# A change to a kernel

A Trainium2 kernel in Tile. Each change is traced through the code before it is run; then its result is given, and at the end why.

## The inputs

From the reference program:

~~~python
D_MODEL = 2048
BATCH = 1
SEQ = 512
DEPTH = 1
DEC_BATCH = 8
DEC_SEQ = 1
PAST_LEN = 4096
PAGE_SIZE = 128
MIX_WIDTH = D_MODEL
DN_WIDTH = MIX_WIDTH // 2
DN_HEADS = 8
DN_HEAD_DIM = DN_WIDTH // DN_HEADS
CONV_W = 4
CHUNK = 64
POOL_WIDTH = MIX_WIDTH - DN_WIDTH
POOL_WINDOWS = (2, 4, 8, 16)
N_POOL_GROUPS = len(POOL_WINDOWS)
POOL_GROUP = POOL_WIDTH // N_POOL_GROUPS
POOL_BUF = max(POOL_WINDOWS) - 1
D_FF = -(-8 * D_MODEL // (3 * 256)) * 256
IN_COLS = 4 * DN_WIDTH + 2 * DN_HEADS + POOL_WIDTH
EPS = 1e-6
kernel_name = "hymba_gdn_pool_decoder_step"
_drawn_inputs = setup_inputs
def setup_inputs(seed: int = 0) -> dict:
    key = jax.random.key(seed)
    ks = jax.random.split(key, 20)
    f32 = jnp.float32
    def nrm(k, shape, scale):
        return jax.random.normal(k, shape, f32) * scale
    x_prompt = nrm(ks[0], (BATCH, SEQ, D_MODEL), 1.0)
    x_sample = nrm(ks[1], (DEC_BATCH, DEC_SEQ, D_MODEL), 1.0)
    state_delta = nrm(ks[2], (DEPTH, DEC_BATCH, DN_HEADS, DN_HEAD_DIM, DN_HEAD_DIM), DN_HEAD_DIM ** -0.5)
    state_conv = nrm(ks[3], (DEPTH, DEC_BATCH, CONV_W - 1, 3 * DN_WIDTH), 1.0)
    state_pool = nrm(ks[4], (DEPTH, DEC_BATCH, POOL_BUF, POOL_WIDTH), 1.0)
    norm_mix = 1.0 + nrm(ks[5], (DEPTH, D_MODEL), 0.02)
    w_in = nrm(ks[6], (DEPTH, D_MODEL, IN_COLS), D_MODEL ** -0.5)
    conv_w = nrm(ks[7], (DEPTH, CONV_W, 3 * DN_WIDTH), CONV_W ** -0.5)
    a_log = jnp.log(jax.random.uniform(ks[8], (DEPTH, DN_HEADS), f32, 1.0, 16.0))
    dt = jnp.exp(jax.random.uniform(ks[9], (DEPTH, DN_HEADS), f32, math.log(1e-3), math.log(1e-1)))
    dt_bias = dt + jnp.log(-jnp.expm1(-dt))
    dn_norm = 1.0 + nrm(ks[10], (DEPTH, DN_HEAD_DIM), 0.02)
    w_pool = nrm(ks[11], (DEPTH, N_POOL_GROUPS, POOL_GROUP, POOL_GROUP), POOL_GROUP ** -0.5)
    pool_scale = 1.0 + nrm(ks[12], (DEPTH, POOL_WIDTH), 0.1)
    w_out = nrm(ks[13], (DEPTH, MIX_WIDTH, D_MODEL), (2 * DEPTH * MIX_WIDTH) ** -0.5)
    norm_ffn = 1.0 + nrm(ks[14], (DEPTH, D_MODEL), 0.02)
    w_gate_up = nrm(ks[15], (DEPTH, D_MODEL, 2 * D_FF), D_MODEL ** -0.5)
    w_down = nrm(ks[16], (DEPTH, D_FF, D_MODEL), (2 * DEPTH * D_FF) ** -0.5)
    norm_final = 1.0 + nrm(ks[17], (D_MODEL,), 0.02)
    return {"x_prompt": x_prompt, "x_sample": x_sample,
            "state_delta": state_delta, "state_conv": state_conv, "state_pool": state_pool,
            "norm_mix": norm_mix, "w_in": w_in, "conv_w": conv_w, "a_log": a_log,
            "dt_bias": dt_bias, "dn_norm": dn_norm, "w_pool": w_pool, "pool_scale": pool_scale,
            "w_out": w_out, "norm_ffn": norm_ffn, "w_gate_up": w_gate_up, "w_down": w_down,
            "norm_final": norm_final}
def setup_inputs(seed=0):
    import zlib
    import numpy as np
    out = dict(_drawn_inputs(seed))
    spreads = {}
    factors = {'dn_norm': 8.0, 'norm_ffn': 5.457, 'norm_final': 2.816}
    for name, (base, spread) in spreads.items():
        noise = np.random.default_rng([zlib.crc32(name.encode()), seed]).standard_normal(out[name].shape)
        drawn = base * np.exp(spread * noise) if base else spread * noise
        out[name] = __import__('jax').numpy.asarray(drawn.astype(out[name].dtype))
    for name, factor in factors.items():
        out[name] = (out[name] * factor).astype(out[name].dtype)
    return out
~~~

## The kernel

This version passes the check below. Parts that the changes do not touch are left out, as marked.

~~~python
from contextlib import ExitStack
import concourse.bass as bass
import concourse.tile as tile
from concourse import mybir
from concourse._compat import with_exitstack
from concourse.masks import make_identity
F32 = mybir.dt.float32
F32R = mybir.dt.float32r
I32 = mybir.dt.int32
AF = mybir.ActivationFunctionType
ALU = mybir.AluOpType
AX = mybir.AxisListType
PSUM = bass.MemoryType.PSUM
DRAM = bass.MemoryType.DRAM
P = 128
D = 2048
KT = D // P
NB = 8
SEQ = 512
NTOK = NB + SEQ
H = 8
NCH = 4
# ... lines 23 to 26 left out
CHUNKS = ((0, 264), (264, 520))
HALF = NTOK // 2
FP = FT // 2
SIZES = (7, 7, 8)
HG = 8
# ... lines 32 to 35 left out
SKEW = 3
AHEAD = 2000
class Weave:
    def __init__(self):
        self.tracks, self.wait, self.now = ([], []), [0, 0], 0
    def add(self, task, track=0, delay=0):
        self.tracks[track].append((task, self.now + delay))
    def step(self):
        self.now += 1
        for i, tasks in enumerate(self.tracks):
            self.wait[i] -= 1
            while tasks and self.wait[i] <= 0 and self.now >= tasks[0][1]:
# ... lines 48 to 52 left out
    def finish(self, track):
        while self.tracks[track]:
            self.step()
@with_exitstack
def decoder_kernel(ctx, tc, x_prompt, x_sample, state_delta, state_conv, state_pool, norm_mix, w_in,
# ... lines 58 to 61 left out
    te, act, dve, pool, sp = nc.tensor, nc.scalar, nc.vector, nc.gpsimd, nc.sync
    const = ctx.enter_context(tc.tile_pool(name="const", bufs=1))
    dram = ctx.enter_context(tc.tile_pool(name="dram", bufs=1, space=DRAM))
    ps_mm = ctx.enter_context(tc.tile_pool(name="ps_mm", bufs=3, space=PSUM))
    ps_dn = ctx.enter_context(tc.tile_pool(name="ps_dn", bufs=5, space=PSUM))
    wpl = ctx.enter_context(tc.tile_pool(name="wpl", bufs=3))
    xs_ = ExitStack()
    xpl = xs_.enter_context(tc.tile_pool(name="xpl", bufs=1))
    mpl = ctx.enter_context(tc.tile_pool(name="mpl", bufs=1, side="right"))
    c1s = ExitStack()
    c1 = c1s.enter_context(tc.tile_pool(name="c1", bufs=1, side="right"))
    def pst():
        return ps_dn.tile([P, 512], F32, tag="dn", name="dn")
# ... lines 75 to 101 left out
    xh = xpl.tile([P, KT, NTOK], F32R, name="xh")
    xl = xpl.tile([P, KT, NTOK], F32R, name="xl")
    mixa = mpl.tile([P, 8, NTOK], F32, name="mixa")
    mixb = mpl.tile([P, 8, NTOK], F32, name="mixb")
    mix = [mixa[:, k, :] for k in range(8)] + [mixb[:, k, :] for k in range(8)]
    xhk = [xh[:, k, :] for k in range(KT)]
    xlk = [xl[:, k, :] for k in range(KT)]
    xs_d = dram.tile([KT, P, NTOK], F32, name="xs_d")
    h_d = dram.tile([KT, P, NTOK], F32, name="h_d")
    a_d = dram.tile([FP, P, 8, HALF], F32, name="a_d")
    weave = Weave()
    def granule(view, k0, n, mcols, parts=None):
        raw = wpl.tile([P, HG * P], F32, tag="raw", name="raw")
        hi = wpl.tile([P, HG * P], F32R, tag="hi", name="hi")
        lo = wpl.tile([P, HG * P], F32R, tag="lo", name="lo")
        f = n * mcols
        def load():
            sp.dma_start(raw[:, :f].rearrange("p (k c) -> p k c", k=n), view[:, k0:k0 + n, :])
        def cut(eng):
            if eng is act:
                act.copy(hi[:, :f], raw[:, :f])
            else:
                dve.tensor_tensor(lo[:, :f], raw[:, :f], hi[:, :f].bitcast(F32), op=ALU.subtract)
        if parts is None:
            with tc.high_priority(offset=AHEAD):
                load()
                cut(act)
                cut(dve)
        else:
            parts.append((load, cut))
        return (hi[:, :f].rearrange("p (k c) -> p k c", k=n),
                lo[:, :f].rearrange("p (k c) -> p k c", k=n))
    def weights(view, K, parts=None):
        ng = -(-K // HG)
        sizes = [K // ng + (1 if i < K % ng else 0) for i in range(ng)]
        out = []
        k0 = 0
        for n in sizes:
            hi, lo = granule(view, k0, n, P, parts)
            for j in range(n):
                out.append((hi[:, j, :], lo[:, j, :]))
            k0 += n
        return out
    def accumulators():
        return [ps_mm.tile([P, c1 - c0], F32, tag="mm", name="mm") for c0, c1 in CHUNKS]
    def step(acc, w, hi, lo, ci, k):
        c0, c1 = CHUNKS[ci]
        wh, wl = w[k]
        te.matmul(acc[ci], wh, hi[k][:, c0:c1], start=(k == 0), stop=False)
        te.matmul(acc[ci], wh, lo[k][:, c0:c1], start=False, stop=False)
        te.matmul(acc[ci], wl, hi[k][:, c0:c1], start=False, stop=(k == len(w) - 1))
    def product(w, hi, lo, evict, acc=None, done=0, skew=SKEW):
        K = len(w)
        acc = acc or accumulators()
        def finish(ci):
            with tc.high_priority(offset=AHEAD):
                evict(ci, *CHUNKS[ci], acc[ci])
        for i in range(K + skew):
            if i < K:
                if i >= done:
                    step(acc, w, hi, lo, 0, i)
                if i == K - 1:
                    finish(0)
            if i >= skew:
                step(acc, w, hi, lo, 1, i - skew)
                if i < K + skew - 1:
                    weave.step()
        finish(1)
        weave.step()
# ... lines 171 to 176 stand in the diff
    def rsqrt_wide(r, v, t):
        act.activation(t, v, AF.Sqrt)
        dve.reciprocal(r, t)
        dve.tensor_tensor(t, v, r, op=ALU.mult)
        dve.tensor_tensor(t, t, r, op=ALU.mult)
        dve.tensor_scalar(t, t, -0.5, 1.5, op0=ALU.mult, op1=ALU.add)
        dve.tensor_tensor(r, r, t, op=ALU.mult)
    def win_view(c0):
        return w_in[0].rearrange("(k p) c -> p k c", p=P)[:, :, c0:c0 + P]
    prm = const.tile([P, 160], F32, name="prm")
    wba_raw = c1.tile([P, KT, 16], F32, name="wba_raw")
# ... lines 188 to 193 left out
    def nffn(k):
        return prm[:, 112 + k:113 + k]
# ... lines 196 to 200 left out
    with tc.tile_pool(name="ph0", bufs=2) as ph0, tc.high_priority(offset=10 * AHEAD), tc.manual_schedule():
        pr1 = ph0.tile([P, P], F32, name="pr1", bufs=1)
        pr2 = ph0.tile([32, P], F32, name="pr2", bufs=1)
        ss0 = ph0.tile([P, 10], F32, name="ss0", bufs=1)
        rs0 = ph0.tile([P, 8], F32, name="rs0", bufs=1)
        rb = ph0.tile([P, NTOK], F32, name="rb", bufs=1)
        sel = ph0.tile([P, NB], F32, name="sel", bufs=1)
        xts = [ph0.tile([P, D if ti else P], F32, name=f"xt{ti}", bufs=1) for ti in range(5)]
        def span(ti):
            return slice(NB + P * (ti - 1), NB + P * ti) if ti else slice(0, NB)
        def square_sums(ti, eng, cols=slice(0, D), j=0):
            src, out = xts[ti][:, cols], ss0[:, 2 * ti + j:2 * ti + j + 1]
            sq = ph0.tile([P, D], mybir.dt.bfloat16, name=f"sq{j}", bufs=1)[:, :src.shape[1]]
            if eng is act:
                act.activation(sq, src, AF.Square, accum_out=out)
            else:
                dve.scalar_tensor_tensor(sq, src, 1.0, src, op0=ALU.mult, op1=ALU.mult, accum_out=out)
# ... lines 218 to 268 left out
        for load, cut in parts[:3]:
# ... lines 270 to 291 left out
        def spill(kg):
            half, r = (mixa, mixb)[kg // 2], slice(4 * (kg % 2), 4 * (kg % 2) + 4)
# ... lines 294 to 322 left out
        for half in range(2):
# ... lines 324 to 353 left out
        for half in range(2):
# ... lines 355 to 424 left out
    HB = H * NB
    u_d = dram.tile([HB, P], F32, name="u_d")
    kns = const.tile([P, H, NB], F32, name="kns")
    sgb = const.tile([P, 2, H, NB], F32, name="sgb")
    with ExitStack() as p1:
# ... lines 430 to 432 left out
        def d1tile(tag, shape, name, dtype=F32):
# ... lines 434 to 452 left out
            bas = d1tile("s0", [32, NTOK], "bas")
# ... lines 454 to 540 left out
        def load_rows(rows, tags):
            out = []
            r0 = 0
# ... lines 544 to 566 left out
        def states():
# ... lines 568 to 614 left out
        def qkv_tile(sec, h, out, w=None, acc=None, done=0):
# ... lines 616 to 618 left out
            def evict(ci, c0, c1, acc):
                if ci == 0:
                    act.copy(ext[:, 3:3 + 256], acc[:, NB:264])
                    act.copy(ccs[:, :, t], acc[:, 0:NB])
                else:
                    act.copy(ext[:, 3 + 256:3 + 512], acc)
# ... lines 625 to 648 left out
        def keys(h):
            kT, nn = mixb[:, h % 4, 0:SEQ], mixb[:, 4 + h % 4, 0:SEQ]
            kd = kds[h] = d1tile("kd", [P, SEQ], "kd")
            _, dm = decay(h)
# ... lines 653 to 658 left out
            ss = d1tile("ss", [P, NCH], "ss")
# ... lines 660 to 700 left out
        def delta(h, qT, vT):
# ... lines 702 to 717 left out
            ss = d1tile("ss", [P, NCH], "ss")
# ... lines 719 to 749 left out
            S = None
            for c in range(NCH):
# ... lines 752 to 768 left out
                S2 = d1tile("S", [P, P], "S")
# ... lines 770 to 775 left out
                S = S2
# ... lines 777 to 796 left out
        def sample_norms():
# ... lines 798 to 807 left out
            sq = take(192).rearrange("p (a h b) -> p a h b", a=3, h=H)
# ... lines 809 to 823 left out
        def sample_product(h):
            pk = pst()
            for hf in range(2):
                s0 = d1tile("uu", [P, 4, P], "s0")
# ... lines 828 to 833 left out
        def sample_out():
# ... lines 835 to 838 left out
            ks, qs, t1, us = take(HB), take(HB), take(HB), take(HB)
            eg = sgb[:, 0].rearrange("p h b -> p (h b)")
# ... lines 841 to 881 left out
        def z_tile(h):
            w = weights(win_view(3072 + h * P), KT)
            def evict(ci, c0, c1, acc):
                act.activation(mix[h][:, c0:c1], acc, AF.Silu)
            product(w, xhk, xlk, evict)
        wpv = w_pool[0].rearrange("g (k p) c -> p g k c", p=P)
        def pool_tile(t, operands):
# ... lines 889 to 891 left out
            pe0 = d1tile("s0", [P, 528], "pe0")
            pool.memset(pe0[:, 0:15], 0.0)
            def evict(ci, c0, c1, acc):
                if ci == 0:
                    act.copy(pe0[:, 15:15 + 256], acc[:, NB:264])
                    act.copy(pcs[:, :, t], acc[:, 0:NB])
                else:
                    act.copy(pe0[:, 15 + 256:15 + 512], acc)
# ... lines 900 to 918 left out
        def pool_mix(gi, dh, dl):
            hi, lo = granule(wpv[:, gi], 0, 2, 256)
            yield 1
            for mo in range(2):
                w = [(hi[:, k, mo * P:(mo + 1) * P], lo[:, k, mo * P:(mo + 1) * P]) for k in range(2)]
                m = 8 + 2 * gi + mo
                for ci, (c0, c1) in enumerate(CHUNKS):
                    acc = {ci: pst()[:, :c1 - c0]}
# ... lines 927 to 931 left out
        def pool_out():
# ... lines 933 to 938 left out
            yield 1
# ... lines 940 to 943 left out
            sp.dma_start(np_prompt[0, 0].rearrange("j (t p) -> (j t) p", p=P), st[:120, :])
        def qv_tiles(h):
            utf = utfs[h % 2].rearrange("p a c j -> p (a c) j")
            for q in range(4):
                r = slice(32 * q, 32 * q + 32)
                sp.dma_start(utf[r, :, r], ud_d[h, q].rearrange("a c s j -> s (a c) j"))
            qT = d1tile("s0", [P, SEQ], "qT")
# ... lines 951 to 955 left out
        for b in range(2):
            for h in range(4 * b, 4 * b + 4):
                qkv_tile(1, h, mixb[:, h % 4, 0:SEQ],
                         *{0: (w_first, acc_first, KT), 1: (w_second, acc_second, 8)}.get(h, ()))
                if h == 0:
                    weave.add(states())
# ... lines 962 to 974 left out
        def operands(t):
            gi = t // 2
            if gi not in splits:
                tags = ("ext", "ext") if gi == 3 else (("aq", "vs"), ("qts", "xt_"))[gi % 2]
                dh = [d1tile(x, [P, NTOK], "dh", F32R) for x in tags]
                dl = [d1tile("kd", [P, NTOK], "dl", F32R) for _ in range(2)]
                splits[gi] = dh, dl
            return splits[gi][0][t % 2], splits[gi][1][t % 2]
        for t in (6, 7, 4, 5, 2, 3, 0, 1):
            pool_tile(t, operands)
            if t % 2:
                weave.add(pool_mix(t // 2, *splits[t // 2]), 1, 12 if t > 1 else 7)
        weave.add(pool_out(), 0, 3)
# ... lines 988 to 994 stand in the diff
            if i == 14:
# ... lines 996 to 1001 stand in the diff
                step(acc_out, w, his, los, 1, i - SKEW)
            weave.step()
    c1s.close()
    def stacked(name, bufs=1, side="left"):
        stack = ExitStack()
        return stack, stack.enter_context(tc.tile_pool(name=name, bufs=bufs, side=side, reuse_waits="tile"))
# ... lines 1008 to 1062 stand in the diff
    FIRST = ("M1", "M2", "M4", "M7", "M6", "M5", "M3")
    STEADY = ("M1", "M4", "M7", "M6", "M5", "M2", "M3")
    fb = mixb.rearrange("p k c -> p (k c)")
    quarters = mixa[:, 0:4, :].rearrange("p k c -> p (k c)").rearrange("p (q c) -> p q c", q=8)
    rows = [mix[m] for m in (4, 5, 10, 11, 12, 13, 14, 15)]
    def load_raw(src, t=None):
        if t is None:
            t = wpl.tile([P, HG * P], F32, tag="raw", name="raw")
        t = t[:, :src.shape[1] * P]
        sp.dma_start(t.rearrange("p (k c) -> p k c", c=P), src)
        return t
    def cut_raw(raw, pool_=wpl):
        n = raw.shape[1]
        hi = pool_.tile([P, HG * P], F32R, tag="hi", name="hi")[:, :n]
        lo = pool_.tile([P, HG * P], F32R, tag="lo", name="lo")[:, :n]
        act.copy(hi, raw)
        dve.tensor_tensor(lo, raw, hi.bitcast(F32), op=ALU.subtract)
        return [x.rearrange("p (k c) -> p k c", c=P) for x in (hi, lo)]
    def passes(acc, w, form, start=True, stop=True, ks=None):
        (wh, wl), (xf, xg) = w, forms[form]
        for k in ks or range(wh.shape[1]):
            te.matmul(acc, wh[:, k, :], xf[:, k, :], start=start and k == 0, stop=False)
            te.matmul(acc, wh[:, k, :], xg[:, k, :], start=False, stop=False)
            te.matmul(acc, wl[:, k, :], xf[:, k, :], start=False, stop=stop and k == wh.shape[1] - 1)
    class Pair:
        def __init__(self, view, out):
            self.view, self.out, self.raw, self.w, self.bank = view, out, {}, {}, {}
        def load(self, name, t=None):
            self.raw[name] = load_raw(self.view(int(name[1]) - 1, int(name[2]) - 1), t)
        def cut(self, name, pool_=wpl):
            self.w[name] = cut_raw(self.raw[name], pool_)
        def add(self, name):
            r = self.raw
            a, b, dst, op = {"S3": ("A11", "A21", "A21", ALU.subtract), "S2": ("A22", "S3", "A22", ALU.subtract),
                             "S1": ("S2", "A11", "A11", ALU.add), "S4": ("A12", "S2", "A12", ALU.subtract)}[name]
            r[name] = r[dst]
            dve.tensor_tensor(r[name], r[a], r[b], op=op)
        def multiply(self, n):
            self.bank[n] = pst()[:, :HALF]
            passes(self.bank[n], self.w[FORM[n][0]], FORM[n][1])
        def combine(self, n):
            m1, u2, u3 = (cm[:, q, :] for q in range(3))
# ... lines 1105 to 1118 left out
        def plain(self, hook):
# ... lines 1120 to 1127 left out
            passes(c[0], w["A11"], "T1", stop=False)
            self.cut("A22")
            hook(1)
            self.out(0, 0, cm[:, 0, :], b0)
            passes(c[1], w["A21"], "T1", stop=False)
            hook(2)
            passes(c[0], w["A12"], "B22", start=False)
            b1 = pst()[:, :HALF]
            passes(b1, w["A22"], "B21")
            hook(3)
            self.out(0, 1, cm[:, 0, :], c[0])
            self.out(1, 0, cm[:, 1, :], b1)
            passes(c[1], w["A22"], "B22", start=False)
            hook(4)
            self.out(1, 1, cm[:, 1, :], c[1])
    def strassen(pairs, r21, hook, extra, order=FIRST):
        steps = [(q, n) for q in range(len(pairs)) for n in (order if q == len(pairs) - 1 else STEADY)]
        def block(i):
            return (pairs[steps[i][0]], FORM[steps[i][1]][0]) if i < len(steps) else (None, "")
        for i, (q, n) in enumerate(steps):
            j = i % 7
            hook(q, j)
            if q + 1 < len(pairs):
                swap = q + 2 == len(pairs) and order is FIRST
                name = {0: "A21", 2: "A11", 3: "A12" if swap else "A22", 4: "A22" if swap else "A12"}.get(j)
                if name:
                    pairs[q + 1].load(name, r21 if name == "A21" else None)
            (p, name), (p4, name4) = block(i + 3), block(i + 4)
            pool_ = extra if i % 4 == 0 else wpl
            if name4 in ("S1", "S2", "S3"):
                p4.add(name4)
            if name and name != "S4":
                p.cut(name, pool_)
            if name4 == "S4":
                p4.add(name4)
            pairs[q].multiply(n)
            pairs[q].combine(n)
            if name == "S4":
                p.cut(name, pool_)
    def gate_out(i, half, a, b):
        c = slice(HALF * half, HALF * half + HALF)
        dve.tensor_tensor(sg[:, i, c], a, b, op=ALU.add)
        act.activation(sg[:, i, c], sg[:, i, c], AF.Silu)
    def up_out(i, half, a, b):
        dve.tensor_tensor(quarters[:, 4 + 2 * i + half, :], a, b, op=ALU.add)
    def ffn_pair(fp, up):
        return Pair(lambda i, j: wgv[:, 8 * j:8 * j + 8, up * FF + (2 * fp + i) * P:up * FF + (2 * fp + i + 1) * P],
                    up_out if up else gate_out)
    gu = [ffn_pair(fp, up) for fp in range(FP) for up in range(2)]
    def gated(fp):
        dve.tensor_tensor(quarters[:, 0:4, :], quarters[:, 4:8, :],
                          sg.rearrange("p i (h c) -> p (i h) c", h=2), op=ALU.mult)
    def to_dram(fp):
        q = quarters
        pool.tensor_tensor(q[:, 4:8:2, :], q[:, 1:4:2, :], q[:, 0:2, :], op=ALU.subtract)
# ... lines 1183 to 1188 stand in the diff
        for j, t0 in enumerate((0, P, HALF - P)):
            te.matmul(pn[:, 2 * j:2 * j + 2], sqa[:, HALF * half + t0:HALF * half + t0 + P], ones[:, 0:2],
                      start=True, stop=True)
        sv = p2a.tile([P, 3], F32, tag="sv", name="sv")
        rv = p2a.tile([P, 3], F32, tag="rv", name="rv")
        dve.tensor_scalar(sv, pn[:, 0:6].rearrange("p (j o) -> p j o", o=2)[:, :, 0], 1.0 / D, EPS,
                          op0=ALU.mult, op1=ALU.add)
        pow_mhalf(rv, sv)
        return rv
    def diagonals(rv):
        dg = p2a.tile([P, HALF], F32, tag="dg", name="dg", bufs=1)
        for j, (t0, n) in enumerate(((0, P), (P, P), (2 * P, HALF - 2 * P))):
            dve.tensor_scalar(dg[:, t0:t0 + n], ident[:, P - n:P], rv[:, j:j + 1], None, op0=ALU.mult)
        return dg
    def spread(half, dg):
# ... lines 1204 to 1211 stand in the diff
        for k0 in (0, n):
            x = part(hk, half, k0, k0 + n)
            dve.tensor_tensor(x, x, rb.rearrange("p (o c) -> p o c", o=1).broadcast_to([P, n, HALF]), op=ALU.mult)
# ... lines 1215 to 1277 stand in the diff
    fls = {}
    for x in ("B22", "T1", "T2", "T3"):
        fls[x], fl = stacked("fl" + x)
        forms[x] = form_tiles(fl, x)
    fls["T4"], fl = stacked("flT4")
    t4h = fl.tile([P, 8, HALF], F32R, name="T4h")
    g1, g2, g3 = ([pst()[:, :HALF] for _ in range(2)] for _ in range(3))
    passes(g1[0], gu[0].w["A11"], "B11")
    passes(g1[1], gu[0].w["A21"], "B11", ks=range(4))
    rv = roots(1)
    gu[0].cut("A12")
    gu[1].load("A21")
    passes(g1[1], gu[0].w["A21"], "B11", ks=range(4, 8))
    dg = diagonals(rv)
    cut_form("B21", part(1, 0))
    spread(1, dg)
    gu[0].cut("A22", sc0)
    gu[1].load("A12")
    passes(g2[0], gu[0].w["A12"], "B21")
    passes(g2[1], gu[0].w["A22"], "B21")
    for j in range(2):
        act.copy(cm[:, j, :], g1[j])
    normed(0, 1)
    subtract(part(0, 0), part(0, 1), part(0, 0))
    cut_form("T1", part(0, 0))
    for j in range(2):
        gate_out(j, 0, cm[:, j, :], g2[j])
    passes(g3[0], gu[0].w["A11"], "T1", stop=False)
    passes(g3[1], gu[0].w["A21"], "T1", stop=False)
    normed(1, 1)
    cut_form("B22", part(1, 1))
    passes(g3[0], gu[0].w["A12"], "B22", start=False)
    passes(g3[1], gu[0].w["A22"], "B22", start=False)
    gu[1].cut("A11")
    gu[1].load("A22")
    subtract(part(0, 1), part(1, 1), part(0, 1))
    gu[1].cut("A21")
    gu[2].load("A11")
    cut_form("T3", part(0, 1))
    for j in range(2):
        gate_out(j, 1, cm[:, j, :], g3[j])
    gu[1].cut("A12")
    subtract(part(1, 1), part(1, 1), part(0, 0))
    cut_form("T2", part(1, 1))
    sc0s.close()
    p2as.close()
    flls, fll = stacked("fll", side="right")
    forms["T4"] = (t4h, fll.tile([P, 8, HALF], F32R, name="T4l"))
    subtract(part(1, 0), part(1, 0), part(1, 1))
    def second(step):
        if step == 0:
            gu[2].load("A22")
            cut_form("T4", part(1, 0))
            gu[2].load("A21", fb[:, 0:1024])
        elif step == 1:
            gu[2].load("A12")
        elif step == 2:
            gu[2].cut("A11")
            gu[2].add("S3")
        elif step == 3:
            gu[2].cut("A22")
        else:
            gu[2].cut("S3")
            gu[2].add("S2")
    gu[1].plain(second)
    QUARTER = ("B11", "B12", "B21", "B22", "T1", "T2", "T3", "T4")
    wdq = w_down[0].rearrange("(q j p) c -> p q j c", j=2, p=P)
    stage, spare, staged = [], [], {}
    def fetch(name, part_):
        n = SIZES[part_]
        staged[name] = []
        for r in range(0, n, 2):
            k = min(2, n - r)
            if part_ == 0:
                st = rows[len(spare) % len(rows)]
                spare.append(name)
            else:
                st = stage[-1][1].tile([P, NTOK], F32, tag="st", name="st", bufs=7)
            st = st.rearrange("p (k c) -> p k c", k=2)[:, 0:k, :]
            fp = sum(SIZES[:part_]) + r
            pool.dma_start(st, a_d[fp:fp + k, :, QUARTER.index(name), :].rearrange("k p c -> p k c"))
            staged[name].append((r, st))
    def fill(name, part_):
        if name not in staged:
            fetch(name, part_)
        hi, lo = forms[name]
        for r, st in staged.pop(name):
# ... lines 1365 to 1371 stand in the diff
            x = mix[m][:, c0:c1]
            first = m == 2 * ORDER[0]
            sq = sq2 if first else wdp.tile([P, NTOK], F32, tag="sq", name="sq")
            act.activation(sq[:, c0:c1], x, AF.Square)
            act.activation(x, x, AF.Copy, scale=nfin(m))
            if not first:
                adding.append((sq[:, c0:c1], sq2[:, c0:c1]))
    def add_up(eng=pool):
        while adding:
            sq, total = adding.pop(0)
            eng.tensor_tensor(total, total, sq, op=ALU.add)
    def down_pair(part_, mp):
        q0, q1 = sum(SIZES[:part_]), sum(SIZES[:part_ + 1])
        def out(i, half, a, b):
            m, c0 = 2 * mp + i, HALF * half
            x = mix[m][:, c0:c0 + HALF]
            dve.tensor_tensor(x, x, a, op=ALU.add)
            dve.tensor_tensor(x, x, b, op=ALU.add)
            if part_ == len(SIZES) - 1:
                if mp == ORDER[-1]:
                    ready.append((m, c0, c0 + HALF, clock[0]))
                elif half:
                    ready.append((m, 0, NTOK, clock[0]))
        return Pair(lambda i, j: wdq[:, q0:q1, j, (2 * mp + i) * P:(2 * mp + i + 1) * P], out)
    ORDER = (3, 2, 5, 6, 7, 4, 0, 1)
    dps = [[down_pair(part_, mp) for mp in ORDER] for part_ in range(len(SIZES))]
    r21s = fb[:, 0:HG * P], sg.rearrange("p i c -> p (i c)")[:, 0:HG * P]
    TAIL = {0: ("+A21",), 2: ("+A11",), 3: ("+A12",), 4: ("+A22",), 5: ("A11",), 6: ("A21",)}
    LAST = {0: ("+A11", "+A21", "+A12", "T3"), 1: ("+A22", "B11"), 2: ("A11",), 3: ("T1", "A21"), 4: ("A12", "B21", "<B22")}
    HEAD = {0: ("B22", "+A11", "+A22", "+A21"), 1: ("+A12",), 2: ("A11", "S3", "T2"), 3: ("A22",), 4: ("-S3", "S2")}
    def turn(events, p, r21, part_=0):
        for x in events:
            if x[0] == "+":
                p.load(x[1:], r21 if x == "+A21" else None)
            elif x[0] in "A-":
                p.cut(x.strip("-"))
# ... lines 1408 to 1413 left out
    def run(pairs, r21, hook=None, order=FIRST, last=None):
        if stage:
            stage.pop()[0].close()
        def during(q, j):
            if hook:
                hook(q, j)
            if last and q == len(pairs) - 1:
                turn(TAIL.get(j, ()), last, r21)
        xcs, xcp = stacked("xc")
        strassen(pairs, r21, during, xcp, order)
        xcs.close()
        stage.append(stacked("st"))
    def cross(part_, last, done=None, then=None):
        r21, r21_ = r21s if part_ == 0 else r21s[1:] * 2
        last.cut("A12")
        fill("T4", part_)
        last.plain(lambda step: turn(LAST[step], dps[part_][0], r21, part_))
        if done:
            done()
        dps[part_][0].plain(lambda step: turn(HEAD[step], dps[part_][1], r21_, part_))
        if then:
            then()
    def hidden(q, j):
# ... lines 1437 to 1442 stand in the diff
        clock[0] += 1
# ... lines 1444 to 1450 stand in the diff
    for mp in ORDER[1:]:
        for m in (2 * mp, 2 * mp + 1):
            pool.dma_start(mix[m], h_d[m])
    for part_ in range(1, len(SIZES)):
        run(dps[part_ - 1][1:-1], r21s[1], None, STEADY, dps[part_ - 1][-1])
        cross(part_, dps[part_ - 1][-1])
    stage.pop()[0].close()
    wds, wdp = stacked("wd", side="right")
    sq2 = wdp.tile([P, NTOK], F32, name="sq2")
    run(dps[-1][1:], r21s[1], sums)
    for _ in range(2):
        squares(True)
        add_up(dve)
    stage.pop()[0].close()
    for x in ("T4", "T3", "T2"):
        fls[x].close()
    NT = NTOK // 5
    fins, fin = stacked("fin")
    def token_roots(tiles):
        pn = pst()
        n = len(tiles)
        for j, t in enumerate(tiles):
            te.matmul(pn[:NT, 2 * j:2 * j + 2], sq2[:, NT * t:NT * t + NT], ones[:, 0:2], start=True, stop=True)
        sv = wdp.tile([P, 3], F32, tag="sv", name="sv", bufs=2)
        rv = wdp.tile([P, 3], F32, tag="rv", name="rv", bufs=2)
# ... lines 1476 to 1478 left out
        return {t: rv[:NT, j:j + 1] for j, t in enumerate(tiles)}
    def tokens(t, r):
        ot = fin.tile([P, D], F32, name=f"ot{t}")[:NT]
        for kg in range(4):
            pt = pst()[:NT]
            for kk in range(4):
                te.transpose(pt[:, kk * P:(kk + 1) * P], mix[4 * kg + kk][:, NT * t:NT * t + NT], ident)
            o = ot[:, 512 * kg:512 * (kg + 1)]
            if kg % 2 == 0:
                act.activation(o, pt, AF.Copy, scale=r)
            else:
                dve.tensor_scalar(o, pt, r, None, op0=ALU.mult)
                c = slice(512 * (kg - 1), 512 * (kg + 1))
                if t == 0:
                    sp.dma_start(y_sample.rearrange("b s d -> (b s) d")[:, c], ot[:NB, c])
                r0 = max(NT * t, NB)
                sp.dma_start(y_prompt[0][r0 - NB:NT * t + NT - NB, c], ot[r0 - NT * t:, c])
# ... lines 1496 to 1501 left out
    fins.close()
    for x in ("T1", "B22"):
        fls[x].close()
    cms.close()
# ... lines 1506 to 1513 left out
def kernel(**inputs):
# ... lines 1515 to 1521 left out
    for name in _INS:
        a = _np.ascontiguousarray(inputs[name])
        arrays[f"in_{name}_dram"] = a
        args.append(nc.dram_tensor(f"in_{name}_dram", a.shape, _mybir.dt.from_np(a.dtype), kind="ExternalInput").ap())
    for i, (shape, dtype) in enumerate(_OUTS):
        dt = _mybir.dt.from_np(_np.dtype(dtype))
        args.append(nc.dram_tensor(f"out_{i}_dram", shape, dt, kind="ExternalOutput").ap())
# ... lines 1529 to 1532 left out
~~~

## The check

Each version is built for the chip and then run in the instruction-level simulator with its race detector on. The run must end, and the outputs must be finite and agree with the reference within bounds. A version can fail by a data race, a semaphore race, a deadlock, NaN or inf, wrong values, a read of memory that it has not written, or a refusal by the build. The simulator fills memory that was never written with NaN and refuses most reads of bytes that still belong to an earlier tile. Tile gives a tile its slot at its first write; tiles of one tag take their slots in the order in which the code first writes them, while other ready work may be reordered; a deadlock over slots is found when the kernel is built.

## Change 1, to the kernel above

~~~diff
--- before.py
+++ after.py
@@ -171,6 +171,17 @@
     def split(hi, lo, src):
         act.copy(hi, src)
         dve.tensor_tensor(lo, src, hi.bitcast(F32), op=ALU.subtract)
+    def part(hk, half, k0=0, k1=8):
+        return (mixa, mixb)[hk][:, k0:k1, HALF * half:HALF * half + HALF]
+    def subtract(dst, a, b):
+        n = dst.shape[1]
+        for r in (slice(0, n // 2), slice(n // 2, n)):
+            dve.tensor_tensor(dst[:, r, :], a[:, r, :], b[:, r, :], op=ALU.subtract)
+    def mixed(k0, k1):
+        b11, b12, b21, b22 = (part(hk, half, k0, k1) for hk in range(2) for half in range(2))
+        subtract(b12, b22, b12)
+        subtract(b22, b22, b11)
+        subtract(b21, b21, b22)
     def pow_mhalf(out, src):
         n = src.shape[0]
         pool.tensor_tensor(out, src, mhalf[:n, :src.shape[1]], op=ALU.pow)
@@ -988,7 +999,9 @@
         order = [*range(8), 14, 15, 12, 13, 10, 11, 8, 9]
         for k in order[:14]:
             split(xhk[k], xlk[k], mix[k])
-        w = weights(w_out[0].rearrange("(k p) c -> p k c", p=P)[:, :, 0:P], KT)
+        subtract(part(0, 0), part(0, 1), part(0, 0))
+        mixed(2, 8)
+        w = weights(w_out[0].rearrange("(k p) c -> p k c", p=P)[:, :, 8 * P:9 * P], KT)
         w, his, los = ([x[k] for k in order] for x in (w, xhk, xlk))
         acc_out = accumulators()
         for i in range(KT + SKEW):
@@ -996,6 +1009,7 @@
                 weave.finish(1)
                 for k in order[14:]:
                     split(xhk[k], xlk[k], mix[k])
+                mixed(0, 2)
             if i < KT:
                 step(acc_out, w, his, los, 0, i)
             if i >= SKEW:
@@ -1008,55 +1022,18 @@
     f12s, f12 = stacked("f12", side="right")
     def form_tiles(pool_, name):
         return tuple(pool_.tile([P, 8, HALF], F32R, name=name + x) for x in "hl")
-    forms = {"B11": form_tiles(f12, "b11"), "B21": form_tiles(f12, "b21")}
+    b11, b21 = form_tiles(f12, "b11"), form_tiles(f12, "b21")
     p2as, p2a = stacked("p2a", side="right")
     sqa = p2a.tile([P, NTOK], F32, name="sqa")
     rb2 = p2a.tile([P, NTOK], F32, name="rb2")
     sc0s, sc0 = stacked("sc0", side="right")
+    t4s, t4p = stacked("t4p", side="right")
+    p2s, p2 = stacked("p2", side="right")
+    cm = p2.tile([P, 3, HALF], F32, name="cmo")
     wov = w_out[0].rearrange("(k p) c -> p k c", p=P)
-    p2s, p2 = stacked("p2", 2, "right")
-    def add_squares(m, c0, c1, pool_, sqa):
-        if m == 0:
-            act.activation(sqa[:, c0:c1], mix[m][:, c0:c1], AF.Square)
-        else:
-            sq = pool_.tile([P, 264], F32, tag="sq", name="sq", bufs=1)
-            act.activation(sq[:, :c1 - c0], mix[m][:, c0:c1], AF.Square)
-            dve.tensor_tensor(sqa[:, c0:c1], sqa[:, c0:c1], sq[:, :c1 - c0], op=ALU.add)
-    def sample_state(h, hf):
-        bs = slice(4 * hf, 4 * hf + 4)
-        s0 = p2.tile([P, 4, P], F32, tag="s0", name="s0")
-        pool.dma_start(s0, state_delta[0, bs, h].rearrange("b k v -> k b v"))
-        ub = p2.tile([P, 4, P], F32, tag="ub", name="ub")
-        r0 = h * NB + 4 * hf
-        pool.dma_start(ub.rearrange("p b v -> p (b v)"),
-                       u_d[r0:r0 + 4, :].rearrange("(o b) v -> o (b v)", o=1).broadcast_to([P, 4 * P]))
-        kv = kns[:, h, bs].rearrange("p (b o) -> p b o", o=1).broadcast_to([P, 4, P])
-        eg = sgb[:, 0, h, bs].rearrange("p (b o) -> p b o", o=1).broadcast_to([P, 4, P])
-        pool.tensor_tensor(ub, ub, kv, op=ALU.mult)
-        pool.tensor_tensor(s0, s0, eg, op=ALU.mult)
-        pool.tensor_tensor(ub, ub, s0, op=ALU.add)
-        pool.dma_start(nd_sample[0, bs, h].rearrange("b k v -> k b v"), ub)
-    def residual(m):
-        xr = p2.tile([P, NTOK], F32, tag="xr", name="xr")
-        sp.dma_start(xr, xs_d[m])
-        def evict(ci, c0, c1, acc):
-            dve.tensor_tensor(mix[m][:, c0:c1], acc, xr[:, c0:c1], op=ALU.add)
-            add_squares(m, c0, c1, p2, sqa)
-        return evict
-    def scaled(m):
-        act.activation(mix[m], mix[m], AF.Copy, scale=nffn(m))
-    for m in range(KT - 2):
-        evict = residual(m)
-        if m:
-            product(weights(wov[:, :, m * P:(m + 1) * P], KT), xhk, xlk, evict)
-            scaled(m - 1)
-        else:
-            for ci, (c0, c1) in enumerate(CHUNKS):
-                evict(ci, c0, c1, acc_out[ci])
-        act.dma_start(h_d[m], mix[m])
-        sample_state(*divmod(m, 2))
-        if m in (6, 13):
-            sample_state(*divmod(KT - 2 + m // 7, 2))
+    forms = {"B11": (xh[:, 0:8, 0:HALF], xl[:, 0:8, 0:HALF]), "B21": (xh[:, 8:16, 0:HALF], xl[:, 8:16, 0:HALF]),
+             "B22": (xh[:, 8:16, HALF:], xl[:, 8:16, HALF:]), "T1": (xh[:, 0:8, HALF:], xl[:, 0:8, HALF:]),
+             "T2": b11, "T3": b21, "T4": form_tiles(t4p, "t4o")}
     wgv = w_gate_up[0].rearrange("(k p) c -> p k c", p=P)
     FORM = {"M1": ("A11", "B11"), "M2": ("A12", "B21"), "M3": ("S4", "B22"), "M4": ("A22", "T4"),
             "M5": ("S1", "T1"), "M6": ("S2", "T2"), "M7": ("S3", "T3")}
@@ -1183,6 +1160,23 @@
         pool.tensor_tensor(q[:, 5, :], q[:, 3, :], q[:, 4, :], op=ALU.subtract)
         pool.tensor_tensor(q[:, 7, :], q[:, 2, :], q[:, 5, :], op=ALU.subtract)
         pool.dma_start(a_d[fp], q)
+    def sample_state(i):
+        h, hf = divmod(i, 2)
+        bs = slice(4 * hf, 4 * hf + 4)
+        s0 = ssp.tile([P, 4, P], F32, tag="s0", name="s0")
+        pool.dma_start(s0, state_delta[0, bs, h].rearrange("b k v -> k b v"))
+        ub = ssp.tile([P, 4, P], F32, tag="ub", name="ub")
+        r0 = h * NB + 4 * hf
+        pool.dma_start(ub.rearrange("p b v -> p (b v)"),
+                       u_d[r0:r0 + 4, :].rearrange("(o b) v -> o (b v)", o=1).broadcast_to([P, 4 * P]))
+        yield
+        kv = kns[:, h, bs].rearrange("p (b o) -> p b o", o=1).broadcast_to([P, 4, P])
+        eg = sgb[:, 0, h, bs].rearrange("p (b o) -> p b o", o=1).broadcast_to([P, 4, P])
+        pool.tensor_tensor(ub, ub, kv, op=ALU.mult)
+        pool.tensor_tensor(s0, s0, eg, op=ALU.mult)
+        pool.tensor_tensor(ub, ub, s0, op=ALU.add)
+        pool.dma_start(nd_sample[0, bs, h].rearrange("b k v -> k b v"), ub)
+        yield
     ctx.enter_context(tc.manual_schedule())
     def roots(half):
         pn = pst()
@@ -1204,8 +1198,6 @@
         pb = pst()[:, :HALF]
         te.matmul(pb, ones, dg, start=True, stop=True)
         act.copy(rb2[:, HALF * half:HALF * half + HALF], pb)
-    def part(hk, half, k0=0, k1=8):
-        return (mixa, mixb)[hk][:, k0:k1, HALF * half:HALF * half + HALF]
     def normed(hk, half):
         rb = rb2[:, HALF * half:HALF * half + HALF]
         n = 3 if hk else 4
@@ -1215,63 +1207,148 @@
         for k in (14, 15) if hk else ():
             x = part(1, half)[:, k - 8, :]
             dve.scalar_tensor_tensor(x, x, nffn(k), rb, op0=ALU.mult, op1=ALU.mult)
-    def subtract(dst, a, b):
-        for r in (slice(0, 4), slice(4, 8)):
-            dve.tensor_tensor(dst[:, r, :], a[:, r, :], b[:, r, :], op=ALU.subtract)
-    def cut_form(name, src):
+    def cut_form(name, src, k0=0, k1=8):
         hi, lo = forms[name]
-        cuts = [slice(k, k + 2) for k in range(0, 8, 2)]
+        cuts = [slice(k, k + 2) for k in range(k0, k1, 2)]
         for r in cuts:
             act.copy(hi[:, r, :], src[:, r, :])
         for r in cuts:
             dve.tensor_tensor(lo[:, r, :], src[:, r, :], hi[:, r, :].bitcast(F32), op=ALU.subtract)
-    last_m = (KT - 2, KT - 1)
-    raw = {(m, q): load_raw(wov[:, 8 * q:8 * q + 8, m * P:(m + 1) * P]) for m in last_m for q in range(2) if (m, q) != (KT - 1, 1)}
-    wo = {(m, 0): cut_raw(raw[m, 0]) for m in last_m[:1]}
-    raw[KT - 1, 1] = load_raw(wov[:, 8:16, (KT - 1) * P:KT * P])
-    wo[KT - 2, 1] = cut_raw(raw[KT - 2, 1])
-    gu[0].load("A11")
-    wo[KT - 1, 0] = cut_raw(raw[KT - 1, 0])
+    clock, ready, weigh = [0], [], []
+    def out_pair(m0):
+        def out(i, half, a, b):
+            x = mix[m0 + i][:, HALF * half:HALF * half + HALF]
+            dve.tensor_tensor(x, x, a, op=ALU.add)
+            dve.tensor_tensor(x, x, b, op=ALU.add)
+            if half:
+                ready.append((m0 + i, clock[0]))
+        return Pair(lambda i, j: wov[:, 8 * j:8 * j + 8, (m0 + i) * P:(m0 + i + 1) * P], out)
+    def squares_out(now=False):
+        while ready and (now or ready[0][1] < clock[0]):
+            m, _ = ready.pop(0)
+            sq = p2.tile([P, NTOK], F32, tag="sq", name="sq")
+            act.activation(sq, mix[m], AF.Square)
+            pool.dma_start(h_d[m], mix[m])
+            (dve if now else pool).tensor_tensor(sqa, sqa, sq, op=ALU.add)
+            weigh.append((m, clock[0] + 3))
+        while weigh and (now or weigh[0][1] <= clock[0]):
+            m, _ = weigh.pop(0)
+            act.activation(mix[m], mix[m], AF.Copy, scale=nffn(m))
+    PAIRS = (10, 12, 0, 2, 4, 6)
+    ops = [out_pair(m) for m in PAIRS]
+    last = out_pair(KT - 2)
+    r21o = fb[:, 6 * NTOK:6 * NTOK + HG * P]
+    xr = p2.tile([P, NTOK], F32, name="xr")
+    sp.dma_start(xr, xs_d[8])
+    raw9 = [load_raw(wov[:, 8 * k:8 * k + 8, 9 * P:10 * P]) for k in range(2)]
+    ops[0].load("A11")
+    w9 = [cut_raw(raw9[0]), cut_raw(raw9[1], sc0)]
+    ops[0].load("A22")
+    ops[0].load("A12")
+    for k0 in (0, 6):
+        for x in ("T2", "T4"):
+            cut_form(x, part(1, int(x == "T2")), k0, k0 + 2)
+    ops[0].load("A21", r21o)
+    pool.dma_start(mix[9], xs_d[9])
+    for ci, (c0, c1) in enumerate(CHUNKS):
+        dve.tensor_tensor(mix[8][:, c0:c1], acc_out[ci], xr[:, c0:c1], op=ALU.add)
+    act.activation(sqa, mix[8], AF.Square)
+    pool.dma_start(h_d[8], mix[8])
+    weigh.append((8, 0))
+    acc9 = [pst()[:, :HALF] for _ in range(2)]
+    def columns9(ci, kb):
+        c0, c1 = CHUNKS[ci]
+        wh, wl = w9[kb]
+        for j in range(8):
+            k = 8 * kb + j
+            te.matmul(acc9[ci], wh[:, j, :], xhk[k][:, c0:c1], start=k == 0, stop=False)
+            te.matmul(acc9[ci], wh[:, j, :], xlk[k][:, c0:c1], start=False, stop=False)
+            te.matmul(acc9[ci], wl[:, j, :], xhk[k][:, c0:c1], start=False, stop=k == KT - 1)
+    def finish9(ci):
+        c0, c1 = CHUNKS[ci]
+        dve.tensor_tensor(mix[9][:, c0:c1], mix[9][:, c0:c1], acc9[ci], op=ALU.add)
+    columns9(1, 0)
+    ops[0].cut("A11")
+    for x in ("T2", "T4"):
+        cut_form(x, part(1, int(x == "T2")), 2, 6)
+    for m in range(10, 14):
+        pool.dma_start(mix[m], xs_d[m])
+    columns9(1, 1)
+    cut_form("T1", part(0, 0))
+    finish9(1)
+    columns9(0, 0)
+    ops[0].cut("A22")
+    ops[0].add("S3")
+    columns9(0, 1)
+    cut_form("T3", part(0, 1))
+    for m in range(8):
+        pool.dma_start(mix[m], xs_d[m])
+    ops[0].cut("S3")
+    ops[0].add("S2")
+    finish9(0)
+    ready.append((9, 0))
+    def between(q, j):
+        clock[0] += 1
+        squares_out()
+        if q == len(ops) - 1:
+            for x in {0: ("+A21",), 2: ("+A11",), 3: ("+A12",), 4: ("+A22",), 5: ("A11",), 6: ("A21",)}.get(j, ()):
+                if x[0] == "+":
+                    last.load(x[1:], r21o if x == "+A21" else None)
+                else:
+                    last.cut(x)
+            if j == 5:
+                gu[0].load("A11")
+    strassen(ops, r21o, between, sc0, STEADY)
+    for m in (KT - 2, KT - 1):
+        pool.dma_start(mix[m], xs_d[m])
+    last.cut("A12")
     gu[0].load("A21")
-    wo[KT - 1, 1] = cut_raw(raw[KT - 1, 1], sc0)
+    acc_a, acc_b, acc_c = ([pst()[:, :HALF] for _ in range(2)] for _ in range(3))
+    w = last.w
+    passes(acc_a[0], w["A11"], "B11")
+    passes(acc_a[1], w["A21"], "B11")
+    last.cut("A22", sc0)
     gu[0].load("A12")
-    evs = {m: residual(m) for m in last_m}
-    scaled(KT - 3)
-    acc = {}
-    def columns(m, ci, k0, k1):
-        c0, c1 = CHUNKS[ci]
-        if k0 == 0:
-            acc[m, ci] = ps_mm.tile([P, c1 - c0], F32, tag="mm", name="mm")
-        for k in range(k0, k1):
-            wh, wl = (x[:, k % 8, :] for x in wo[m, k // 8])
-            te.matmul(acc[m, ci], wh, xhk[k][:, c0:c1], start=k == 0, stop=False)
-            te.matmul(acc[m, ci], wh, xlk[k][:, c0:c1], start=False, stop=False)
-            te.matmul(acc[m, ci], wl, xhk[k][:, c0:c1], start=False, stop=k == KT - 1)
-    def finish(m, ci):
-        c0, c1 = CHUNKS[ci]
-        evs[m](ci, c0, c1, acc[m, ci])
-        act.dma_start(h_d[m][:, c0:c1], mix[m][:, c0:c1])
-    columns(KT - 2, 0, 0, KT)
-    finish(KT - 2, 0)
-    columns(KT - 1, 0, 0, KT)
-    finish(KT - 1, 0)
-    columns(KT - 2, 1, 0, 5)
+    squares_out(True)
+    def add_to(i, half, acc):
+        x = mix[KT - 2 + i][:, HALF * half:HALF * half + HALF]
+        dve.tensor_tensor(x, x, acc, op=ALU.add)
+    def finish(i, half, acc):
+        c = slice(HALF * half, HALF * half + HALF)
+        add_to(i, half, acc)
+        sq = p2.tile([P, NTOK], F32, tag="sq", name="sq")[:, c]
+        act.activation(sq, mix[KT - 2 + i][:, c], AF.Square)
+        dve.tensor_tensor(sqa[:, c], sqa[:, c], sq, op=ALU.add)
+        act.dma_start(h_d[KT - 2 + i][:, c], mix[KT - 2 + i][:, c])
+    for half in range(2):
+        for i in range(2):
+            add_to(i, half, acc_a[i])
+    passes(acc_b[0], w["A12"], "B21")
+    finish(0, 0, acc_b[0])
+    passes(acc_b[1], w["A22"], "B21")
+    finish(1, 0, acc_b[1])
+    passes(acc_c[0], w["A11"], "T1", stop=False, ks=range(5))
     rv = roots(0)
-    columns(KT - 2, 1, 5, 11)
+    passes(acc_c[0], w["A11"], "T1", stop=False, ks=range(5, 8))
+    passes(acc_c[1], w["A21"], "T1", stop=False, ks=range(3))
     spread(0, diagonals(rv))
-    columns(KT - 2, 1, 11, KT)
+    passes(acc_c[1], w["A21"], "T1", stop=False, ks=range(3, 8))
     normed(0, 0)
+    passes(acc_c[0], w["A12"], "B22", start=False)
+    forms["B11"] = b11
     gu[0].cut("A11")
     gu[0].load("A22")
     cut_form("B11", part(0, 0))
-    finish(KT - 2, 1)
-    columns(KT - 1, 1, 0, KT)
+    finish(0, 1, acc_c[0])
+    passes(acc_c[1], w["A22"], "B22", start=False)
     gu[0].cut("A21")
     gu[1].load("A11")
-    finish(KT - 1, 1)
+    finish(1, 1, acc_c[1])
     normed(1, 0)
+    forms["B21"] = b21
     xs_.close()
     p2s.close()
+    t4s.close()
     cms, cmp_ = stacked("cmp")
     cm = cmp_.tile([P, 3, HALF], F32, name="cm")
     sg = cmp_.tile([P, 2, NTOK], F32, name="sg")
@@ -1365,7 +1442,7 @@
             k = st.shape[1]
             act.copy(hi[:, r:r + k, :], st)
             dve.tensor_tensor(lo[:, r:r + k, :], st, hi[:, r:r + k, :].bitcast(F32), op=ALU.subtract)
-    ready, adding, clock = [], [], [0]
+    adding = []
     def squares(now=False):
         if ready and (now or ready[0][3] < clock[0]):
             m, c0, c1, _ = ready.pop(0)
@@ -1437,6 +1514,8 @@
         if j == 1 and q % 2 == 0:
             gated(q // 2)
             to_dram(q // 2)
+        if q % 2 == 1 and j in (0, 3) and q < 32:
+            next(states[q // 2])
     def sums(q, j):
         add_up(pool if q < 6 else dve)
         squares(q == 6 and j > 4)
@@ -1444,7 +1523,10 @@
         if q == 6 and j == 5:
             squares(True)
             add_up(dve)
+    sss, ssp = stacked("ss", 2, "right")
+    states = [sample_state(i) for i in range(16)]
     run(gu[2:-1], r21s[0], hidden, STEADY, gu[-1])
+    sss.close()
     for m in (6, 7):
         pool.dma_start(mix[m], h_d[m])
     cross(0, gu[-1], lambda: gated(FP - 1), lambda: to_dram(FP - 1))
~~~

### Trace

1. The hunks in the diff's order.
   - Hunk 1 adds `part`, `subtract` with slices of `n // 2`, and `mixed`.
   - Hunk 2 rewrites halves of `mixa`/`mixb` in place, and the first `w_out` column block is 8 instead of 0.
   - Hunk 3 calls `mixed(0, 2)` at `i == 14`.
   - Hunk 4 maps forms B11, B21, B22 and T1 onto `xh`/`xl`, T2 and T3 onto `b11`/`b21`, and T4 onto pool `t4p`. It adds `cm` in `p2` and removes the per-column `product` loop.
   - Hunk 5 makes `sample_state` a generator on pool `ssp`.
   - Hunks 6 and 7 drop the old `part` and `subtract`, and give `cut_form` a k range. They add `out_pair`, `squares_out`, column 9 by `columns9`/`finish9` into `acc9`, a Strassen run over six pairs, and a plain last pair.
   - Hunks 8 to 10 change `ready, adding, clock`, drive the sample states from `hidden`, and open and close `ss`.

2. Hunks 1 to 3, the algebra. `order[:14]` is 0..7, 14, 15, 12, 13, 10, 11. `split` reads each of these before `subtract(part(0, 0), part(0, 1), part(0, 0))` turns part(0,0) into B12-B11 = T1. `mixed(2, 8)` then takes mixa blocks 2..7 and mixb blocks 10..15, all already split.
   - b12 becomes B22-B12 = T3, b22 becomes B22-T1 = T2, and b21 becomes B21-T2 = T4.
   - These are the same four differences as the FFN section builds.
   - Slices for n=6 are 0:3 and 3:6; for n=2 they are 0:1 and 1:2, so all blocks are covered.
   - Blocks 8 and 9 are split at `i == 14`, then `mixed(0, 2)` covers k 0, 1, 8, 9. Its T1 input for k 0, 1 was already made by the full-width subtract. Closed.
   - Each in-place operand is exactly the same address range, and fp32 `tensor_tensor` has no 2-port mode by the Trainium skill's page on VectorE perf modes. No overlap hazard arises.

3. Column 8. `acc_out` comes from `accumulators()`, with widths 264 and 256. The evict reads `acc_out[ci]` against `xr[:, c0:c1]` with CHUNKS (0,264), (264,520), so the widths agree. `wov` block 8 matches `8 * P:9 * P`, and `xs_d[8]` is its residual. `mix[8]` lies in mixb block 0, whose T2 and T4 are cut first by `for k0 in (0, 6)`. Tile orders the write after these reads. Closed.

4. Column 9, allocation. `acc9 = [pst()[:, :HALF] for _ in range(2)]`. NTOK = 520, so HALF = 260, and both accumulators are [128, 260].

5. Column 9, the matmuls. `columns9(1, 0)` runs first with `c0, c1 = CHUNKS[ci]` = (264, 520). Its first trip is `te.matmul(acc9[ci], wh[:, j, :], xhk[k][:, c0:c1], ...)` with k = 0. The moving operand is [128, 256] and the output is [128, 260]. Is either width redefined before this line? The printed CHUNKS is ((0, 264), (264, 520)), and the shapes in `accumulators` and in `acc[:, NB:264]` rely on it. HALF is `NTOK // 2`, and the view `xh[:, 0:8, HALF:]` needs 260 to match `form_tiles`. No printed line changes either. A matmul writes one output column per moving column, so the destination names four columns that no moving column feeds.

6. The other chunk. `columns9(0, kb)` streams `xhk[k][:, 0:264]`, 264 columns, into a 260-column output, and the last trip (k = 15) does the same. `finish9(1)` calls `dve.tensor_tensor(mix[9][:, 264:520], mix[9][:, 264:520], acc9[1])`, whose widths are 256, 256 and 260. `finish9(0)` has 264, 264 and 260. A size-1 broadcast does not explain either case. The Trainium skill's page on VectorE write accounting says the elements written must match the destination pattern exactly. The mismatch is met twice on each chunk, at the matmul and at the add, and no schedule avoids it.

7. Would equal shapes save it? Suppose the extents were accepted. `cut_form("T1", part(0, 0))` is issued before `columns9(0, 0)` and writes `xh[:, 0:8, 260:520]`. `columns9(0, 0)` then reads `xhk[k][:, 0:264]` for k 0..7. Columns 260..263 now hold T1 instead of B12, so four tokens of row block 9 would be wrong. `columns9(1, 0)` is issued before the cut and is unaffected. This second fault gives wrong values and ranks behind the shape fault.

8. The Strassen operands. When `strassen(ops, ...)` starts, T2, T4, T1 and T3 have all been cut. B11, B21 and B22 are the original halves of `xh`/`xl`, because T1 replaces only B12. The first multiplies in STEADY order need A11, A22 and S3, and all three are cut beforehand. `S2` is added before the run, as `block(i + 4)` does for M6 of the later pairs. `r21o` is `fb[:, 3120:4144]`, inside mixb blocks 6 and 7 (`mix[14]`, `mix[15]`). Their `xs_d` loads come after the run, and T2/T4 of block 6 are cut first. Closed.

9. The last pair. It is plain: acc_a is A11·B11 and A21·B11, then B21, then T1 (`ks`), then B22. With `stop=False` after T1 and `start=False` on the B22 passes, `acc_c[0]` sums A11·T1 + A12·B22 and `acc_c[1]` sums A21·T1 + A22·B22. B11 and T1 give B12, and `for half in range(2)` adds `acc_a` to both halves. So half 1 receives A·B11 + A·(B12-B11) + A·B22, which is right. `forms["B11"] = b11` rebinds only after the last pair's B11 read, and T2/T3 are no longer used by then. Six `pst` banks exceed the five of `dn`, but `acc_a` is read before `acc_c[0]` is written. Slots follow first writes, so this closes.

10. Sample states. `q % 2 == 1 and j in (0, 3) and q < 32` gives q = 1, 3, ..., 31, sixteen generators with two `next` calls each, against two `yield`s. `gu[2:-1]` has 2·22-3 = 41 pairs, so q reaches 31 and no StopIteration occurs. `ready` and `clock` are now shared. `squares_out(True)` empties `ready` of its two-tuples before the later four-tuples are appended. Closed.

11. Space with `p2` and `t4p` open, in bytes.
   - xh and xl 66560, f12 33280, wpl 36864, mixa and mixb 33280.
   - sqa and rb2 4160, sc0 8192, t4p 16640, p2 (cm, xr, sq) 7280, dg 1040, sv and rv about 64.
   - The sum is 207360 against about 212,800.
   - `const` must fit in the remaining bytes, about 5,400. Its printed prm, kns and sgb take 1408, and the rest is left out. This cannot be settled and is not needed for the finding.

12. Weighing. The width mismatch of steps 5 and 6 comes first and is certain: a 256- or 264-wide moving operand against a 260-wide output, then the same disagreement in `finish9`. It should stop the builder's operand check at the first `columns9` matmul. If extents were somehow tolerated, the overwritten columns of step 7 would give wrong values. The forecast is a refusal by the build.

Verdict before the run: the build refuses it (chance of passing: 3 in 100).

### Result

The version was refused by the build.

~~~text
AssertionError: matmul output free dimension mismatch: expected 256 (rhs free dimension), but got 260
  line 1612, in kernel: decoder_kernel(tc, *args)
  line 1270, in decoder_kernel: columns9(1, 0)
  line 1264, in columns9: te.matmul(acc9[ci], wh[:, j, :], xhk[k][:, c0:c1], start=k == 0, stop=False)
~~~

## Trying a fix

Step 5 found it: `columns9(1, 0)` streams 264 to 520, the message's 256, into a HALF-wide `acc9[1]`, its 260. Cutting `columns9` and `finish9` at HALF mends steps 5 and 6, and step 7's early T1 overwrite; widening only `acc9` would leave step 7.

~~~diff
--- before.py
+++ after.py
@@ -1258,5 +1258,5 @@
     acc9 = [pst()[:, :HALF] for _ in range(2)]
     def columns9(ci, kb):
-        c0, c1 = CHUNKS[ci]
+        c0, c1 = HALF * ci, HALF * ci + HALF
         wh, wl = w9[kb]
         for j in range(8):
@@ -1266,5 +1266,5 @@
             te.matmul(acc9[ci], wl[:, j, :], xhk[k][:, c0:c1], start=False, stop=k == KT - 1)
     def finish9(ci):
-        c0, c1 = CHUNKS[ci]
+        c0, c1 = HALF * ci, HALF * ci + HALF
         dve.tensor_tensor(mix[9][:, c0:c1], mix[9][:, c0:c1], acc9[ci], op=ALU.add)
     columns9(1, 0)
~~~

Both halves are 260 wide, so the matmuls and adds agree with `acc9`. The second half is read at 260 to 520 before `cut_form("T1", ...)` overwrites those columns, and the first half stops at 260. No tile or bank is added. What remains is whatever the refusal hid: the space total of step 11 with its left-out `const` tiles, the new pool `ss`, or slot order in the new Strassen run. Passing is the likelier outcome. Chance of passing: 77 in 100.

The patched version passed the check.

The check accepts the patched version, so the even halves suit the matmuls, `finish9` and all that follows, space and slot order included; it was not run on a chip. The patch cures the fault and gives up no overlap and no part of the change. The two hunks ran only together, so neither is proven alone. No other printed place puts a `CHUNKS` slice into a `HALF`-wide tile.

## Why change 1 failed

The rule that decides comes from the message: a matmul's output must have as many free columns as its moving operand (FP8 DoubleRow, which streams two moving elements per output column, aside). Before the change `accumulators()` cut each tile from `CHUNKS` itself, so `step` and the evictions agreed with it by construction; `columns9` took the slices but not those tiles. The repaired halves, 0:260 and 260:520, still cover all 520 columns of `mix[9]`.

On a chip. The build refuses this version, so no program exists and nothing reaches a chip.

The trace in hindsight. The forecast was right, and step 5 decided it at the first `columns9` call. The second fault, in step 7, recounts as 264 - 260 = 4 columns of blocks 0 to 7; the patched version does not have it, since its `columns9(0, 0)` ends at 260. The wrong values that it would have given were not run. The pass also settles step 11's open doubt whether everything fits. Its sum of printed tiles recounts to 207360, but the full total still rests on left-out lines. The add mismatch of step 6 (256 and 264 against 260) was never reached, so how the builder treats it is not run.

To carry over. When a kernel mixes two splits of one axis, such as `CHUNKS` at 264 and `HALF` at 260, check each new matmul's moving width against its accumulator's width. Then check that a slice meant to read the old values stays clear of any half already overwritten in place.
